# A change to a kernel

A Trainium2 kernel in raw Bass. Each change is traced through the code before it is run; then its result is given, and at the end why.

## The inputs

From the reference program:

~~~python
D_MODEL = 1024
BATCH = 1
SEQ = 1024
DEPTH = 2
GRID_W = 64
CTX_LEN = 256
N_EVEN = (DEPTH + 1) // 2
N_ODD = DEPTH // 2
EPS = 1e-6
CONV_W = 3
GLA_HEADS = 4
GLA_DK = 64
GLA_DV = 128
GLA_RANK = 16
GLA_TAU = 16.0
GLA_CHUNK = 64
GLA_QK = GLA_HEADS * GLA_DK
GLA_V = GLA_HEADS * GLA_DV
HY_WIDTH = 512
HY_EMB = 33
HY_BANDS = (HY_EMB - 1) // 2
HY_HIDDEN = 64
HY_FAST_DECAY = 0.3
HY_SLOW_DECAY = 1.5
HY_TARGET = 1e-2
EV_SPLIT = (GLA_QK, 2 * GLA_QK, 2 * GLA_QK + GLA_V, 2 * GLA_QK + 2 * GLA_V,
            2 * GLA_QK + 2 * GLA_V + GLA_RANK, 2 * GLA_QK + 2 * GLA_V + 2 * GLA_RANK)
EV_IN = 2 * GLA_QK + 2 * GLA_V + 2 * GLA_RANK + 3 * HY_WIDTH
EV_MIX = GLA_V + HY_WIDTH
SC_WIDTH = D_MODEL
N_GROUPS = 4
EXP_PER_GROUP = 8
N_EXPERTS = N_GROUPS * EXP_PER_GROUP
TOP_K = 2
D_EXPERT = 512
MOE_BLOCK = 128
kernel_name = 'hybrid_gla_hyena_shortconv_hmoe_dit'
~~~

The reference program's inputs, by name, type and shape:

~~~text
x: float32 [1, 1024, 1024]
c: float32 [1, 1024]
ctx: float32 [1, 256, 1024]
c_ctx: float32 [1024]
mod_w: float32 [2, 1024, 6144]
mod_b: float32 [2, 6144]
norm_mix: float32 [2, 1024]
norm_ffn: float32 [2, 1024]
norm_final: float32 [1024]
ev_w_in: float32 [1, 1024, 3104]
ev_w_out: float32 [1, 1024, 1024]
gla_wa_f: float32 [1, 16, 256]
gla_ba_f: float32 [1, 256]
gla_wa_b: float32 [1, 16, 256]
gla_ba_b: float32 [1, 256]
gla_norm: float32 [1, 128]
hy_conv_w: float32 [1, 3, 1536]
hy_conv_b: float32 [1, 1536]
hy_w1: float32 [1, 33, 64]
hy_b1: float32 [1, 64]
hy_f1: float32 [1, 64]
hy_w2: float32 [1, 64, 64]
hy_b2: float32 [1, 64]
hy_f2: float32 [1, 64]
hy_w3: float32 [1, 64, 1024]
hy_skip: float32 [1, 512]
od_w_in: float32 [1, 1024, 3072]
od_conv_w: float32 [1, 3, 1024]
od_w_out: float32 [1, 1024, 1024]
rt_w_grp: float32 [2, 1024, 4]
rt_b_grp: float32 [2, 4]
rt_w_exp: float32 [2, 1024, 32]
rt_b_exp: float32 [2, 32]
ex_w1: float32 [2, 32, 1024, 512]
ex_w3: float32 [2, 32, 1024, 512]
ex_w2: float32 [2, 32, 512, 1024]
~~~

## The kernel

This version passes the check below. Parts that the changes do not touch are left out, as marked.

~~~python
from contextlib import ExitStack
import concourse.bass as bass
import numpy as np
from concourse import mybir
F32 = mybir.dt.float32
I32 = mybir.dt.int32
ALU = mybir.AluOpType
ACT = mybir.ActivationFunctionType
AX = mybir.AxisListType
P = 128
D = 1024
SEQ = 1024
CTX = 256
DEPTH = 2
EPS = 1e-6
KC = D // P
TT = SEQ // P
CT = CTX // P
TOK = SEQ + CTX
HEADS, DK, DV, RANK = 4, 64, 128, 16
TAU = 16.0
CH = 64
NCH = SEQ // CH
# ... lines 24 to 28 left out
NG, EPG, NE, FE = 4, 8, 32, 512
# ... lines 30 to 32 left out
ASSIGN = 2 * SEQ
NJ = SEQ // P
CAP = 96
NP = NE * CAP // P
# ... lines 37 to 48 left out
K_ID, K_UT, K_IOTA, K_E64, K_J, K_TV, K_ONE, K_MASK, K_END = 0, 128, 256, 384, 416, 424, 432, 560, 816
def constants():
    cst = np.zeros((P, K_END), np.float32)
    p, c = np.arange(P)[:, None], np.arange(P)[None, :]
    cst[:, K_ID:K_ID + P] = p == c
    cst[:, K_UT:K_UT + P] = p < c
    cst[:, K_IOTA:K_IOTA + P] = c
    cst[:, K_E64:K_E64 + NE] = 64 - np.arange(NE)
    cst[:, K_J:K_J + NJ] = np.arange(NJ)
    cst[:, K_TV:K_TV + TT] = 2 * (np.arange(TT)[None, :] * P + p)
    cst[:, K_ONE:K_ONE + P] = 1.0
    same = (p // CH) == (c // CH)
    mask = np.stack([same & (p <= c), same & (p >= c)], 1).astype(np.int32)
    cst[:, K_MASK:K_END] = mask.reshape(P, 2 * P).view(np.float32)
    t = np.linspace(0.0, 1.0, SEQ, dtype=np.float32)
    pos = np.arange(SEQ, dtype=np.float32)
    nb = (EMB - 1) // 2
    bands = np.linspace(1e-4, nb - 1, nb, dtype=np.float32)
    ang = np.float32(2.0 * np.pi / SEQ) * pos[:, None] * bands[None]
# ... lines 68 to 73 left out
    w = np.pi * (2 * k[None, :] + 1) * np.arange(SEQ)[:, None] / 2048.0
    cs = np.stack([np.cos(w), np.sin(w)])
    fwd = cs.reshape(2, 2, P, 2, 2, KT, P).transpose(2, 5, 0, 4, 3, 1, 6)
    inv = (cs / 1024.0).reshape(2, SEQ // 4, 4, KT, P)[:, :, :, 0::2].transpose(4, 3, 0, 2, 1)
    return {
        "cst": cst, "zT": np.ascontiguousarray(z.T), "win": win,
# ... lines 80 to 82 left out
def build(nc, a, out):
    with ExitStack() as ctx:
# ... lines 85 to 89 left out
        cst = sb("constants", [P, K_END])
# ... lines 91 to 94 left out
        mod = sb("mod", [P, DEPTH, 6, KC])
        mod_ctx = sb("mod_ctx", [P, 2, KC])
        gain_x = sb("gain_x", [P, 2 * DEPTH + 1, KC])
# ... lines 98 to 110 left out
        def at(off, *dims):
            n = int(np.prod(dims))
            v = arena[:, off:off + n]
            if len(dims) == 2:
                return v.rearrange("p (a b) -> p a b", a=dims[0])
            if len(dims) == 3:
                return v.rearrange("p (a b c) -> p a b c", a=dims[0], b=dims[1])
            if len(dims) == 4:
                return v.rearrange("p (a b c d) -> p a b c d", a=dims[0], b=dims[1], c=dims[2])
            return v
        ps = ctx.enter_context(nc.psum_tensor("ps", [P, 8, 512], F32))
        def bank(b):
            return ps[:, b, :]
        ident = cst[:, K_ID:K_ID + P]
# ... lines 125 to 127 left out
        U = at(12288, KC, SEQ)
        UC = at(20480, KC, CTX)
        MIX = at(22528, KC, SEQ)
        HEAD_V = at(26624, TT + CT, GV)
        Q, K, KD = at(31744, SEQ), at(32768, TOK), at(34048, SEQ)
# ... lines 133 to 137 left out
        QP, KP = [at(43520, SEQ), at(1280, SEQ)], [at(44544, TOK), at(0, TOK)]
        HYP = [at(n, KC, P) for n in (2304, 21504, 40960)]
        X0C = at(4096, HC, SEQ)
        STAGE = [[X0C[:, 3], at(11264, SEQ)], [X0C[:, 3], at(11264, SEQ)],
                 [at(43520, SEQ), at(44544, SEQ)], [at(0, SEQ), at(1024, SEQ)]]
# ... lines 143 to 151 left out
        VX = at(8192, HC, SEQ)
        VTM = at(34816, 2, KT, HW)
        X1C = at(20480, SEQ)
        DFT = at(12288, KT, 2, 2, 4 * P)
        YF = at(12288, KT, 4, HW)
        IDFT = at(38912, 2, 2, SEQ)
# ... lines 158 to 162 left out
        PTMP = [at(20480, 2, HW), at(47104, 2, HW)]
# ... lines 164 to 172 left out
        ZT, ARG, TURNS, HH1 = at(47104, SEQ), at(46080, SEQ), at(45056, SEQ), at(44032, SEQ)
        HH2_EARLY, HH2, W3H = at(47104, SEQ), at(40960, SEQ), at(21504, SEQ)
# ... lines 175 to 177 left out
        H = at(38912, TT, D)
        GTM = at(20480, KC, SEQ)
        UQ = [[at(12288, KC, SEQ)[:, 4 * k:4 * k + 4, n * 512:(n + 1) * 512] for n in range(2)] for k in range(2)]
# ... lines 181 to 183 left out
        CGT = at(36864, 2, SEQ)
# ... lines 185 to 188 left out
        XG = at(24576, 2, D)
        XT = at(26624, 2, KC * P)
        YS = at(28672, 2, D)
        XN, VTT, SQ_OUT = at(12288, 2, D), at(14336, 2, KC * P), at(16384, 2, D)
# ... lines 193 to 198 left out
        OVER = at(33632, 2, NP - 1)
# ... lines 200 to 206 left out
        HOT0, RHS0 = at(18432, 2, TT, P), at(34592, 2, TT, NP)
# ... lines 208 to 211 left out
        SLOT_ROW = at(36272, NJ * NE).bitcast(I32)
        SLOT_TOK = at(36528, NJ * NE).bitcast(I32)
        ACTIVE_F = at(36784, NJ, NE)
        ACTIVE = at(37040, NJ * NE).bitcast(I32)
# ... lines 216 to 221 stand in the diff
        CY = at(24576, NCY, 2, D)
        GF = at(34816, D)
# ... lines 224 to 229 stand in the diff
        s_cin = sem("s_cin")
        s_x = sem("s_x")
        slab_full = [sem(f"slab_full{n}") for n in range(RING)]
# ... lines 233 to 322 left out
        hot_ready = sem("hot_ready")
        tab_mm = sem("tab_mm")
# ... lines 325 to 328 left out
        x_full = [sem(f"x_full{b}") for b in range(2)]
        x_T = sem("x_T")
        xt_ready = sem("xt_ready")
# ... lines 332 to 348 left out
        ov_xt = sem("ov_xt")
# ... lines 350 to 415 left out
        def halves_before(l, p):
            return 3 * NP * l + max(3 * p - 1, 0)
# ... lines 418 to 421 left out
        def _(sp):
# ... lines 423 to 436 left out
            def rows_in():
                sp.dma_start(cst[:], a["cst"]).then_inc(s_cin, 16)
                sp.dma_start(c_raw[:, 0], a["c"].rearrange("o (p j) -> p (o j)", j=KC)).then_inc(s_cin, 16)
                sp.dma_start(c_raw[:, 1], a["c_ctx"].rearrange("(p j) -> p j", j=KC)).then_inc(s_cin, 16)
            def moe_weights(l):
                srcs = [a["ex_w1"], a["ex_w3"], a["ex_w2"]]
                n0 = l * NP
                def weights(e, m, halves=(0, 1)):
                    for half in halves:
# ... lines 446 to 461 left out
                weights(0, 0)
                weights(1, 0)
# ... lines 464 to 470 stand in the diff
                weights(1, 2)
                for p in range(NP):
                    freed = [e + 2 for e in range(NE - 2) if last_pass(e) == p]
                    freed_down = [e + 2 for e in range(NE - 2) if last_pass(e) == p - 1]
                    if freed:
                        for m, mm in ((0, up_mm), (1, gate_mm)):
# ... lines 477 to 479 left out
                            sp.wait_ge(mm, n0 + p + 1)
                            for e in freed:
                                weights(e, m, (1,))
                    if freed_down:
# ... lines 484 to 486 left out
                        sp.wait_ge(y_mm, n0 + p)
                        for e in freed_down:
                            weights(e, 2, (1,))
            def moe_overflow(l):
                flag = sp.value_load(ANY[0:1, 0:1])
                with sp.If(flag > 0):
                    with sp.Fori(0, NJ) as t:
                        with sp.Fori(0, NE) as e:
                            n = t * NE + e
                            act_flag = sp.value_load(ACTIVE[0:1, bass.ds(n, 1)])
# ... lines 497 to 512 left out
            def combine(l):
                for b in range(2):
                    sp.wait_ge(y_out[b], 16 * (NP // 2) * (l + 1))
# ... lines 516 to 564 left out
            sp.dma_start(H, a["x"][0].rearrange("(i p) d -> p i d", p=P)).then_inc(tables_in, 16)
            for l in range(DEPTH):
# ... lines 567 to 582 left out
                sp.wait_ge(y_mm, NP * (l + 1))
# ... lines 584 to 586 left out
            for i in range(TT):
                sp.wait_ge(o_ready, i + 1)
                sp.dma_start(out[0, i * P:(i + 1) * P, :], H[:, i, :]).then_inc(s_out, 16)
            sp.wait_ge(s_out, 16 * TT)
        @block.gpsimd
        def _(pool):
# ... lines 593 to 630 left out
            def gates_out():
                pool.wait_ge(m_ready, NSEC)
                for l in range(DEPTH):
                    for g in range(2):
                        pool.dma_start(gate_rows[2 * l + g].rearrange("(p j) -> p j", j=KC), mod[:, l, 3 * g + 2])\
# ... lines 636 to 656 left out
            for t in range(2 * KT):
                pool.wait_ge(dif_ready, t + 1)
                nc.gpsimd.tensor_tensor(HDIF[:, t], HDIF[:, t], WIN[:, t], ALU.mult).then_inc(filt_win, 1)
# ... lines 660 to 670 stand in the diff
                if l or p >= 2:
                    pool.wait_ge(y_out[b], (l * NP + p - b) // 2 * 16)
                pool.indirect_dma_start(
                    rows_y, bass.IndirectOffsetOnAxis(ap=PASS_ROW[:, p:p + 1], axis=0), YS[:, b], None,
                    bounds_check=ASSIGN - 1, oob_is_err=False).then_inc(y_out[b], 16)
            def experts(l):
                for i in range(TT):
                    pool.wait_ge(xn_ready, norm_base[2 * l + 1] + i + 1)
                    pool.dma_start(rows_hn[i * P:(i + 1) * P], XN[:, i % 2]).then_inc(hn_out[i % 2], 16)
# ... lines 680 to 684 left out
                for p in range(NP):
                    if p + 4 < NP:
                        gather(l, p + 4)
                    scatter(l, p)
                for b in range(2):
                    pool.wait_ge(y_out[b], (NP // 2) * (l + 1) * 16)
            def overflow(l):
                pool.wait_ge(tab_ready, l + 1)
                flag = pool.value_load(ANY[0:1, 0:1])
                with pool.If(flag > 0):
                    pool.wait_ge(ov_tab, l + 1)
                    with pool.Fori(0, NOV) as n:
                        nc.gpsimd.tensor_copy(IDX_G[:, 2:3], SLOT_TOK[:, bass.ds(n, 1)]).then_inc(ov_idx, 1)
                        nc.gpsimd.tensor_copy(IDX_S[:, 2:3], SLOT_ROW[:, bass.ds(n, 1)]).then_inc(ov_idx, 1)
                        pool.wait_ge(ov_idx, (n + (l * NOV + 1)) * 2)
                        pool.sem_inc(waited, 1)
                        pool.indirect_dma_start(
                            XG[:, 0], None, rows_hn,
                            bass.IndirectOffsetOnAxis(ap=IDX_G[:, 2:3], axis=0),
                            bounds_check=SEQ - 1, oob_is_err=False).then_inc(ov_x[l], 16)
                        pool.wait_ge(ov_y, n + (l * NOV + 1))
                        pool.sem_inc(waited, 1)
                        pool.indirect_dma_start(
                            rows_y, bass.IndirectOffsetOnAxis(ap=IDX_S[:, 2:3], axis=0), YS[:, 0], None,
                            bounds_check=ASSIGN - 1, oob_is_err=False).then_inc(ov_out[l], 16)
# ... lines 710 to 725 left out
        def _(act):
# ... lines 727 to 741 left out
            def columns(n, target, tiles):
                l = n // 2
                for i in tiles:
                    act.wait_ge(xn_T, norm_base[n] + i + 1)
                    if i < TT:
                        g, b = gain_x[:, n], mod[:, l, 0]
                    else:
                        g, b = gain_x[:, 2 * DEPTH], mod_ctx[:, 0]
                    for j in range(KC // 2, KC):
                        ins = nc.scalar.activation(
                            target(i, j), bank(4 * (i % 2) + 1)[:, (j - 4) * P:(j - 3) * P], ACT.Identity,
# ... lines 753 to 773 left out
            def keep_gates(first, last):
                act.wait_ge(m_used, 2 * NSEC)
                for n in range(first, last):
# ... lines 777 to 792 left out
            def gla_head(h):
# ... lines 794 to 813 left out
                nc.scalar.activation(KD, BB[:, 0:SEQ], ACT.Exp, scale=-1.0 / TAU).then_inc(eb_ready, 1)
                act.wait_ge(er_ready, 3 * (h + 1))
                act.wait_ge(eb_ready, 2 * h + 1)
                nc.scalar.activation(BB[:, 0:SEQ], BB[:, 0:SEQ], ACT.Exp, scale=1.0 / TAU).then_inc(eb_ready, 1)
# ... lines 818 to 892 left out
            def squares(n, i):
# ... lines 894 to 896 left out
                nc.scalar.activation(at(32768, 2, D)[:, i % 2], H[:, i], ACT.Square, accum_out=ss[:, i:i + 1])\
# ... lines 898 to 901 left out
            def normed_rows_and_columns():
                def columns_of(i):
                    act.wait_ge(xn_T, norm_base[2] + i + 1)
                    for j in range(KC):
                        ins = nc.scalar.activation(
                            U[:, j, i * P:(i + 1) * P], bank(TURN_BANKS[i % 2][j // 4])[:, (j % 4) * P:(j % 4 + 1) * P],
                            ACT.Identity, scale=gain_x[:, 2, j:j + 1], bias=mod[:, 1, 0, j:j + 1])
# ... lines 909 to 917 left out
            def od_products():
                act.wait_ge(od_mm, 1)
                nc.scalar.activation(CGT[:, 0, 0:512], bank(0), ACT.Copy).then_inc(od_kept, 1)
                for g in range(1, 3 * NQ):
# ... lines 922 to 924 left out
                    for p, n, done in ((2, 0, 1), (1, 3, 2), (0, 2, 4)):
                        act.wait_ge(od_mm, od_before(g) + done)
# ... lines 927 to 931 left out
            def mix_and_route(l):
                n = 2 * l + 1
                nb, sb_ = norm_base[n], scale_base[n]
                def square(i):
# ... lines 936 to 938 left out
                    nc.scalar.activation(SQ_OUT[:, i % 2], H[:, i], ACT.Square, accum_out=ss[:, i:i + 1])\
# ... lines 940 to 942 left out
                    nc.scalar.activation(rstd[:, i:i + 1], rstd[:, i:i + 1], ACT.Sqrt).then_inc(root_ready, 1)
                def scaled(i):
# ... lines 945 to 952 stand in the diff
                    if i >= 2:
                        act.wait_ge(lg_mm, l * TT + i - 1)
# ... lines 955 to 963 left out
                act.wait_ge(gexp_in, 2 * l + 1)
                nc.scalar.activation(LGD, LGD, ACT.Exp).then_inc(gexp_out, 1)
# ... lines 966 to 975 stand in the diff
                    act.wait_ge(up_mm, l * NP + p + 1)
                    nc.scalar.activation(SL, bank(2), ACT.Silu).then_inc(sl_ready, 1)
                    act.wait_ge(h_T, l * NP + p + 1)
                    nc.scalar.activation(HT, bank(4), ACT.Copy).then_inc(ht_ready, 1)
            def overflow(l):
                flag = act.value_load(ANY[0:1, 0:1])
                with act.If(flag > 0):
                    with act.Fori(0, NOV) as n:
                        act_flag = act.value_load(ACTIVE[0:1, bass.ds(n, 1)])
# ... lines 985 to 1013 left out
        def _(pe):
            def slab_in(n):
                pe.wait_ge(slab_full[n % RING], 16 * slab_loads(n))
            def spare(n, b):
                for _ in range(n):
                    nc.tensor.matmul(bank(b)[:, 0:256], ident, cst[:, 0:256], start=True, stop=True)
# ... lines 1020 to 1025 left out
            def modulation():
# ... lines 1027 to 1029 left out
                nc.tensor.transpose(bank(4)[:, 0:N_ROWS], small_rows[:], ident[0:N_ROWS, 0:N_ROWS])\
                    .then_inc(rows_T, 1)
                for j in range(KC):
                    ins = nc.tensor.transpose(bank(0)[:, j * N_VEC:(j + 1) * N_VEC], VEC[:, j::KC],
                                              ident[0:N_VEC, 0:N_VEC])
                ins.then_inc(rows_T, 1)
                pe.wait_ge(silu_ready, 2)
                for n in range(NMOD):
# ... lines 1038 to 1046 left out
                    if n < NMOD - 1:
                        spare(4, 7)
# ... lines 1049 to 1051 left out
                    if n == 2:
                        fold(0)
                        spare(3, 7)
                fold(1)
            def late_columns(g):
# ... lines 1057 to 1059 left out
                for j in range(KC):
                    ins = nc.tensor.matmul(bank(7)[:, g * KC + j:g * KC + j + 1], ACC[:, g % 2, j * P:(j + 1) * P],
                                           cst[:, K_ONE:K_ONE + 1], start=True, stop=True)
                ins.then_inc(m_cols, 1)
            def transposes(n, i, xn):
# ... lines 1065 to 1068 left out
                for j in range(KC):
                    ins = nc.tensor.transpose(bank(4 * (i % 2) + j // 4)[:, (j % 4) * P:(j % 4 + 1) * P],
                                              xn[:, i % 2, j * P:(j + 1) * P], ident)
# ... lines 1072 to 1168 left out
            def gla_head(h):
# ... lines 1170 to 1176 left out
                for q in range(3):
                    for i in range(4 * q, min(4 * q + 4, TT + CT)):
                        ins = nc.tensor.transpose(bank(2 + q)[:, (i % 4) * P:(i % 4 + 1) * P],
                                                  T1[:, i * P:(i + 1) * P], ident)
# ... lines 1181 to 1203 left out
                for g in range(2):
# ... lines 1205 to 1211 left out
                    for i in range(4 * g, 4 * g + 4):
                        for c in range(2):
                            t0 = (2 * i + c) * CH
                            ins = nc.tensor.matmul(tile(4 + g, i)[c * CH:(c + 1) * CH], Q[:, t0:t0 + CH], ST[:, 2 * i + c],
# ... lines 1216 to 1225 left out
                for half in range(2):
                    for i in range(4 * half, 4 * half + 4):
                        ins = nc.tensor.transpose(bank(half)[:, (i % 4) * P:(i % 4 + 1) * P], OT[:, i], ident)
                    ins.then_inc(o_T, 1)
            def hyena_transposes(c):
# ... lines 1231 to 1240 left out
                for par in range(2):
                    for tc in range(KT):
                        ins = nc.tensor.transpose(bank(b + par)[:, tc * P:(tc + 1) * P],
                                                  VX[:, c, times(par, tc)], ident)
# ... lines 1245 to 1312 left out
            def mix_and_route(l, first, mixed):
                n = 2 * l + 1
                nb, t0 = norm_base[n], TT * l
                ones = cst[:, K_ONE:K_ONE + P]
# ... lines 1317 to 1329 left out
                def turn_rows(i):
# ... lines 1331 to 1337 left out
                    for j in range(KC):
                        ins = nc.tensor.transpose(bank(4 + j // 4)[:, (j % 4) * P:(j % 4 + 1) * P],
                                                  H[:, i, j::KC], ident)
                    ins.then_inc(xn_T, 1)
                def logits(i):
# ... lines 1343 to 1346 left out
                    else:
                        pe.wait_ge(placed, t0 + i)
# ... lines 1349 to 1353 left out
                def places(i):
                    pe.wait_ge(oh_ready, t0 + i + 1)
                    ins = nc.tensor.matmul(bank(6)[:, 64:64 + NE], cst[:, K_UT:K_UT + P], SUMOH[:, i * NE:(i + 1) * NE],
                                           start=True, stop=i == 0)
                    if i:
                        before = SUMOH[:, 0:NE] if i == 1 else RUN[:, i - 1]
# ... lines 1360 to 1366 stand in the diff
                    if i == TT - 1:
                        ins.then_inc(tab_mm, 1)
                for i in range(TT):
# ... lines 1370 to 1379 left out
                spare(2, 2)
                turn_rows(TT - 1)
                spare(4, 2)
                logits(TT - 1)
                table_of_rows(TT - 2)
                spare(12, 2)
                places(TT - 1)
# ... lines 1387 to 1392 stand in the diff
            def overflow_tables(l):
                for n in range(2 * TT):
                    pe.wait_ge(ov_hot, 2 * TT * l + n + 1)
# ... lines 1396 to 1402 left out
            def hidden_columns():
                for j in range(FC):
                    ins = nc.tensor.transpose(bank(4)[:, j * P:(j + 1) * P], HS[:, j * P:(j + 1) * P], ident)
                return ins
            def down(w, half):
                for j in range(FC):
                    ins = nc.tensor.matmul(bank(5 + half), HT[:, j * P:(j + 1) * P],
                                           w[:, j, half * 512:(half + 1) * 512],
                                           start=j == 0, stop=j == FC - 1)
# ... lines 1412 to 1425 stand in the diff
                def pass_up(p, m):
                    x = XT[:, p % 2].rearrange("p (j t) -> p j t", j=KC)
# ... lines 1428 to 1433 left out
                            ins.then_inc(half_mm, 1)
                    return ins
# ... lines 1436 to 1443 stand in the diff
                    hidden_columns().then_inc(h_T, 1)
                def pass_down(p):
                    pe.wait_ge(ht_ready, n0 + p + 1)
                    weights_in(p, 2)
                    if n0 + p:
                        pe.wait_ge(y_ready, 2 * (n0 + p))
                    for j in range(FC):
# ... lines 1451 to 1453 left out
                                                       w_slot(e % 2, 2, FC, D)[:, j, half * 512:(half + 1) * 512],
                                                       start=j == 0, stop=j == FC - 1)
# ... lines 1456 to 1462 stand in the diff
                    pass_ups(p)
                    if p:
# ... lines 1465 to 1468 left out
                spare(12, 0)
                pass_down(NP - 1)
            def overflow(l):
                flag = pe.value_load(ANY[0:1, 0:1])
                with pe.If(flag > 0):
                    overflow_tables(l)
                    with pe.Fori(0, NOV) as n:
                        act_flag = pe.value_load(ACTIVE[0:1, bass.ds(n, 1)])
# ... lines 1477 to 1484 stand in the diff
                                pe.wait_ge(ov_w[m], (n + (l * NOV + 1)) * 16)
                                up(2 + m, w_slot(0, m, KC, FE), XT[:, 0].rearrange("p (j t) -> p j t", j=KC))\
# ... lines 1487 to 1506 left out
            def shortconv():
                pe.wait_ge(ov_left, 5)
                def turn_rows(i):
# ... lines 1510 to 1513 left out
                    for j in range(KC):
                        ins = nc.tensor.transpose(bank(TURN_BANKS[i % 2][j // 4])[:, (j % 4) * P:(j % 4 + 1) * P],
                                                  XN2[:, i % 2, j * P:(j + 1) * P], ident)
# ... lines 1517 to 1547 left out
                spare(14, 0)
                for i in range(5):
                    turn_rows(i)
                    if i < 4:
                        spare(4, 0)
# ... lines 1553 to 1570 left out
                spare(11, 3)
# ... lines 1572 to 1579 left out
        def _(dve):
# ... lines 1581 to 1587 left out
            def link(ins):
                step(ins)
                settle()
# ... lines 1591 to 1615 left out
            def rows_to_columns():
                link(V.tensor_reduce(FOLD, ident.rearrange("p (g r) -> p r g", g=4)[:, 0:2], AX.X, ALU.add))
# ... lines 1618 to 1622 left out
            def modulation():
# ... lines 1624 to 1629 left out
                for s in range(2):
                    for r, dst in ((0, mod[:, 0, s]), (1, mod_ctx[:, s])):
# ... lines 1632 to 1634 left out
                gain(0, mod[:, 0, 1], V_NMIX)
# ... lines 1636 to 1638 left out
            def gain(n, scale, v):
                step(V.scalar_tensor_tensor(out=gain_x[:, n], in0=scale, scalar=1.0, in1=vec_cols[:, :, v],
# ... lines 1641 to 1653 left out
            def late_modulation():
                def columns_in(g):
                    l, s = SECTIONS[g]
                    dve.wait_ge(m_cols, g + 1)
                    V.tensor_tensor(mod[:, l, s], bank(7)[:, g * KC:(g + 1) * KC], vec_cols[:, :, 6 * l + s], ALU.add)\
# ... lines 1659 to 1687 left out
                for l in range(DEPTH):
                    if l:
                        gain(2 * l, mod[:, l, 1], V_NMIX + l)
                    gain(2 * l + 1, mod[:, l, 4], V_NFFN + l)
                settle()
            dve.wait_ge(s_cin, 48)
            for k in range(2):
                step(V.tensor_scalar(row_number[:, k], cst[:, K_TV:K_TV + TT], float(k) - FAR, None, ALU.add))
            rows_to_columns()
            norm(0, X0, at(41984, 2, D),
                 lambda i, j: U[:, j, i * P:(i + 1) * P] if i < TT else UC[:, j, (i - TT) * P:(i - TT + 1) * P],
                 lambda i, j: gain_x[:, 0 if i < TT else 2 * DEPTH, j:j + 1],
                 lambda i, j: mod[:, 0, 0, j:j + 1] if i < TT else mod_ctx[:, 0, j:j + 1], modulation)
# ... lines 1701 to 1713 left out
            def gla_head(h):
# ... lines 1715 to 1732 left out
                V.tensor_tensor(KD, K[:, 0:SEQ], KD, ALU.mult).then_inc(kr_ready, 1)
                dve.wait_ge(eb_ready, 2 * h + 2)
                dve.wait_ge(dup_act, 2 * (h + 1))
                V.tensor_tensor(Q, Q, BB[:, 0:SEQ], ALU.mult).then_inc(kr_ready, 1)
# ... lines 1737 to 1747 left out
                last = [0, 0]
                for n in range(NCC + NCH - 1):
                    for d, r in ((0, fw), (1, bw)):
# ... lines 1751 to 1753 left out
                        if n == 0:
                            last[d] = step(V.tensor_copy(dst, ds(c, r)))
                            continue
                        src = (SCTX if n < NCC else ST[:, c])[r]
                        settle(last[d])
                        last[d] = step(V.scalar_tensor_tensor(out=dst, in0=src, scalar=decay[r, c:c + 1],
# ... lines 1760 to 1763 left out
                for g in range(2):
                    dve.wait_ge(a_mm, 2 * h + g + 1)
                    mask = cst[:, K_MASK:K_END].bitcast(I32).rearrange("p (a b) -> p a b", a=2)
# ... lines 1767 to 1785 left out
            def conv(dst, src, w0, bias):
# ... lines 1787 to 1790 left out
                link(V.scalar_tensor_tensor(out=dst[:, 1:], in0=src[:, 0:SEQ - 1], scalar=w0(0), in1=dst[:, 1:],
                                            op0=ALU.mult, op1=ALU.add))
                return V.scalar_tensor_tensor(out=dst[:, 0:SEQ - 1], in0=src[:, 1:], scalar=w0(2),
                                              in1=dst[:, 0:SEQ - 1], op0=ALU.mult, op1=ALU.add)
# ... lines 1795 to 1837 left out
            for g in range(2):
                for q in (0, 2, 4, 6):
                    even, odd = USUM[g][q], USUM[g][q + 1]
                    held = UHELD[q] if g else even
                    done = 16 + 8 * g + q
# ... lines 1843 to 1845 left out
                    else:
                        dve.wait_ge(butterfly, done + 1)
# ... lines 1848 to 1850 left out
            for kt in range(KT):
# ... lines 1852 to 1861 left out
                for row, second, op in ((0, 0, ALU.subtract), (2, 2, ALU.add)):
                    t0, t1 = (PTMP[row // 2][:, q] for q in range(2))
                    step(V.tensor_tensor(y[:, row + 1], u[0], w[:, second], ALU.mult))
                    step(V.tensor_tensor(y[:, row], u[2], w[:, 2 - second], ALU.mult))
                    n = step(V.tensor_tensor(t0, u[1], w[:, second + 1], ALU.mult))
# ... lines 1867 to 1870 left out
                    link(V.tensor_tensor(t0, t0, t1, op))
                    step(V.tensor_tensor(y[:, row], y[:, row + 1], t0, ALU.add))
                    ins = V.tensor_tensor(y[:, row + 1], y[:, row + 1], t0, ALU.subtract)
# ... lines 1874 to 1888 left out
            for c in range(HC):
                for par in range(2):
                    n = 2 * c + par
                    dve.wait_ge(idft_mm, n + 1)
                    sl = slice(par, SEQ - 1 + par, 2)
# ... lines 1894 to 1900 left out
            def mix_and_route(l, tmp):
                n = 2 * l + 1
                nb, rb, t0 = norm_base[n], root_base[n], TT * l
                hots = HOTS_OF.rearrange("p (k t e) -> p k t e", k=2, t=TT)
                dve.wait_ge(gate_in, 32 * (l + 1))
                dve.wait_ge(small_in, SMALL0 + 64 * l)
# ... lines 1907 to 1912 stand in the diff
                    m = 2 * i + half
                    dve.wait_ge(out_mm, 2 * TT * l + m + 1)
                    cs = slice(half * 512, (half + 1) * 512)
                    link(V.tensor_tensor(tmp[:, half], bank(m % 4), gates[:, 0, cs], ALU.mult))
                    V.tensor_tensor(H[:, i, cs], H[:, i, cs], tmp[:, half], ALU.add).then_inc(h_ready, 1)
# ... lines 1918 to 1925 left out
                def columns_of(i):
# ... lines 1927 to 1929 left out
                    if i >= 2:
                        dve.wait_ge(lg_mm, t0 + i - 1)
                    V.tensor_copy(VTT[:, i % 2, 0:512], bank(4)).then_inc(u_ready, 1)
                def first_of(dst, values, top, n_of, key, best, value=None):
                    link(V.scalar_tensor_tensor(out=key, in0=values, scalar=top, in1=cst[:, K_E64:K_E64 + n_of],
# ... lines 1935 to 1938 left out
                def route(i):
# ... lines 1940 to 1943 left out
                    dve.wait_ge(lg_mm, t0 + i + 1)
# ... lines 1945 to 1964 left out
                def place(i):
# ... lines 1966 to 1970 left out
                    dve.wait_ge(placed, t0 + i + 1)
# ... lines 1972 to 1975 left out
                    shape = [P, 2, NP - 1]
                    link(V.scalar_tensor_tensor(
                        out=OVER, in0=slot.unsqueeze(2).to_broadcast(shape), scalar=1.0 / P,
                        in1=cst[:, K_IOTA + 1:K_IOTA + NP].unsqueeze(1).to_broadcast(shape),
                        op0=ALU.mult, op1=ALU.is_ge))
                    link(V.tensor_reduce(pass_, OVER, AX.X, ALU.add))
                    for k in range(2):
                        step(V.tensor_scalar(RHS0[:, k, i], cst[:, K_IOTA:K_IOTA + NP], PASS_OF[:, k, i:i + 1],
# ... lines 1984 to 1987 left out
                    link(V.tensor_tensor(HOT0[:, :, i], cst[:, K_IOTA:K_IOTA + P].unsqueeze(1).to_broadcast(shape),
                                         slot.unsqueeze(2).to_broadcast(shape), ALU.is_equal))
                    dve.sem_inc(hot_ready, 1)
# ... lines 1991 to 2006 left out
                route(TT - 1)
                V.tensor_tensor(LGD, LG[:, :, 0:NG], SC[:, 0].unsqueeze(2).to_broadcast([P, TT, NG]), ALU.subtract)\
# ... lines 2009 to 2016 stand in the diff
                    step(V.tensor_scalar(ACTIVE_F[:, j], bank(4)[:, 0:NE], float(CAP + P * j), None, ALU.is_gt))
                settle()
# ... lines 2019 to 2034 left out
            def overflow_tables(l):
                for b in range(2):
                    dve.wait_ge(y_out[b], 16 * (NP // 2) * (l + 1))
# ... lines 2038 to 2040 left out
                link(V.tensor_tensor(OVER_ALL, slot.unsqueeze(2).to_broadcast(shape),
                                     cst[:, K_J:K_J + NJ].unsqueeze(1).to_broadcast(shape), ALU.is_ge))
# ... lines 2043 to 2047 left out
                for n in range(2 * TT):
# ... lines 2049 to 2051 left out
                    step(V.tensor_scalar(HOT[:, k], cst[:, K_IOTA:K_IOTA + P], SC[:, 12 + k, i:i + 1], None,
                                         ALU.is_equal))
                    step(V.tensor_scalar(JEQ[:, k], cst[:, K_J:K_J + NJ], SC[:, 10 + k, i:i + 1], None, ALU.is_equal))
# ... lines 2055 to 2058 left out
                                         OV[:, k].unsqueeze(1).to_broadcast(shape), ALU.mult))
                    settle()
                    dve.sem_inc(ov_hot, 1)
# ... lines 2062 to 2082 stand in the diff
                    hidden().then_inc(hs_ready, 1)
                def pass_rows(p):
                    b = p % 2
                    if n0 + p >= 2:
                        dve.wait_ge(y_out[b], (n0 + p - b) // 2 * 16)
                    for half in range(2):
                        cs = slice(half * 512, (half + 1) * 512)
                        dve.wait_ge(y_mm, n0 + p + 1)
                        V.tensor_tensor(YS[:, b, cs], bank(5 + half), gates[:, 1, cs], ALU.mult).then_inc(y_ready, 1)
                x_cols(0)
                for p in range(NP):
                    if p + 1 < NP:
# ... lines 2095 to 2098 left out
                pass_rows(NP - 1)
            def overflow(l):
# ... lines 2101 to 2103 left out
                with dve.If(flag > 0):
                    overflow_tables(l)
                    with dve.Fori(0, NOV) as n:
# ... lines 2107 to 2113 stand in the diff
                            dve.wait_ge(ov_ymm, n + (l * NOV + 1))
                            for half in range(2):
                                cs = slice(half * 512, (half + 1) * 512)
# ... lines 2117 to 2120 left out
                        with dve.Else():
                            for s in (ov_xt, ov_hs, ov_y):
                                dve.sem_inc(s, 1)
                with dve.Else():
# ... lines 2125 to 2127 left out
                    dve.sem_inc(ov_xt, NOV)
# ... lines 2129 to 2131 left out
            def add_rows(l, i, between):
                dve.wait_ge(cy_full[i % NCY], 16 * (l * TT // NCY + i // NCY + 1))
                link(V.scalar_tensor_tensor(out=H[:, i], in0=CY[:, i % NCY, 0], scalar=GATE[:, 0, i:i + 1],
                                            in1=H[:, i], op0=ALU.mult, op1=ALU.add))
                between()
                V.scalar_tensor_tensor(out=H[:, i], in0=CY[:, i % NCY, 1], scalar=GATE[:, 1, i:i + 1],
                                       in1=H[:, i], op0=ALU.mult, op1=ALU.add).then_inc(cy_used, 1)
# ... lines 2139 to 2141 left out
            def combine_and_turn():
                def scaled(i):
# ... lines 2144 to 2147 left out
                    V.tensor_scalar(XN2[:, i % 2].rearrange("t (c p) -> t p c", p=P),
                                    H[:, i].rearrange("t (p c) -> t p c", c=KC),
# ... lines 2150 to 2157 left out
            def combine_and_finish():
                for i in range(TT + 1):
# ... lines 2160 to 2163 left out
                    if i:
# ... lines 2165 to 2168 left out
                        V.scalar_tensor_tensor(out=H[:, i - 1], in0=H[:, i - 1], scalar=rstd[:, i - 1:i], in1=GF,
                                               op0=ALU.mult, op1=ALU.mult).then_inc(o_ready, 1)
            def shortconv():
# ... lines 2172 to 2194 left out
                def plain_outputs():
                    for n in range(1, 4):
                        m, half = (1, 0, 1)[n - 1], (0, 1, 1)[n - 1]
                        dve.wait_ge(od_mm, n + 1)
                        last = step(V.tensor_copy(CGT[:, m, half * 512:(half + 1) * 512], bank(2 * m + half)))
                    settle(last)
                    dve.sem_inc(od_done, 1)
                def outputs(g):
# ... lines 2203 to 2212 left out
                    for i, (x, m, half, done) in enumerate(((bank(b + 3), 0, 1, 5), (p7, 1, 1, 5), (bank(b + 2), 1, 0, 6))):
                        dst = out[:, m, half * 512:(half + 1) * 512]
                        dve.wait_ge(od_mm, od_before(g) + done)
# ... lines 2216 to 2257 left out
def kernel(**inputs):
# ... lines 2259 to 2266 left out
    out = nc.dram_tensor("out_0_dram", (1, SEQ, D), F32, kind="ExternalOutput").ap()
# ... lines 2268 to 2270 left out
~~~

## The check

Each version is built for the chip and then run in the instruction-level simulator with its race detector on. The run must end, and the outputs must be finite and agree with the reference within bounds. A version can fail by a data race, a semaphore race, a deadlock, NaN or inf, wrong values, a read of memory that it has not written, or a refusal by the build. The simulator fills memory that was never written with NaN and refuses most reads of bytes that still belong to an earlier tile.

## Change 1, to the kernel above

~~~diff
--- before.py
+++ after.py
@@ -216,6 +216,8 @@
         ANY_F, ANY = at(37296, 4), at(37300, 4).bitcast(I32)
         GATE, PASS_F = at(37376, 2, TT), at(37376 + NP, NP)
         PASS_ROW, PASS_TOK = at(37376 + 2 * NP, NP).bitcast(I32), at(37376 + 3 * NP, NP).bitcast(I32)
+        TOK_F, PIECE_F = at(37472, NP), at(37504, 4 * NP)
+        PIECE, QUARTER = at(37600, 4 * NP).bitcast(I32), at(37696, 1)
         OVER_ALL = at(28672, 2 * TT, NJ)
         IDX_G = at(37304, 4).bitcast(I32)
         IDX_S = at(37308, 4).bitcast(I32)
@@ -224,6 +226,7 @@
         XN2, TURN_BANKS = at(20480, 2, D), ((6, 7), (1, 3))
         rows_hn = nc.dram_tensor("normed_rows", (SEQ, D), F32, kind="Internal").ap()
         filter_hidden = nc.dram_tensor("filter_hidden", (HID, SEQ), F32, kind="Internal").ap()
+        row_pieces = rows_hn.rearrange("s (g f) -> (s g) f", g=4)
         rows_y = nc.dram_tensor("expert_rows", (ASSIGN, D), F32, kind="Internal").ap()
         gate_rows = nc.dram_tensor("gate_rows", (2 * DEPTH, D), F32, kind="Internal").ap()
         s_rows = sem("s_rows")
@@ -464,7 +467,7 @@
                 sp.wait_ge(lg_mm, TT * (l + 1))
                 sp.wait_ge(hn_out[0], 16 * (TT // 2) * (l + 1))
                 sp.wait_ge(hn_out[1], 16 * (TT // 2) * (l + 1))
-                sp.wait_ge(x_full[0], 16 * (l * NP // 2 + 1))
+                sp.wait_ge(x_full[0], 64 * (l * NP // 2 + 1))
                 weights(0, 2 if l else 1)
                 weights(1, 1)
                 sp.wait_ge(tab_ready, l + 1)
@@ -660,11 +663,13 @@
             def gather(l, p):
                 b = p % 2
                 if p >= 2:
-                    pool.wait_ge(x_T, 2 * (l * NP + p - 1))
-                    pool.wait_ge(x_full[b], (l * NP + p - b) // 2 * 16)
-                pool.indirect_dma_start(
-                    XG[:, b], None, rows_hn, bass.IndirectOffsetOnAxis(ap=PASS_TOK[:, p:p + 1], axis=0),
-                    bounds_check=SEQ - 1, oob_is_err=False).then_inc(x_full[b], 16)
+                    pool.wait_ge(x_T, l * NP + p - 1)
+                    pool.wait_ge(x_full[b], (l * NP + p - b) // 2 * 64)
+                for t in range(4):
+                    pool.indirect_dma_start(
+                        XG[:, b, t * 256:(t + 1) * 256], None, row_pieces,
+                        bass.IndirectOffsetOnAxis(ap=PIECE[:, t * NP + p:t * NP + p + 1], axis=0),
+                        bounds_check=4 * SEQ - 1, oob_is_err=False).then_inc(x_full[b], 16)
             def scatter(l, p):
                 b = p % 2
                 pool.wait_ge(y_ready, 2 * (l * NP + p + 1))
@@ -945,8 +950,8 @@
                     act.wait_ge(ms_ready, sb_ + 2 * i + 2)
                     if i >= 2:
                         act.wait_ge(hn_out[i % 2], 16 * (l * (TT // 2) + i // 2))
-                    nc.scalar.activation(XN[:, i % 2].rearrange("t (c p) -> t p c", p=P),
-                                         H[:, i].rearrange("t (p c) -> t p c", c=KC), ACT.Identity,
+                    nc.scalar.activation(XN[:, i % 2].rearrange("t (g c r) -> t g c r", g=4, c=KC),
+                                         H[:, i].rearrange("t (g r c) -> t g c r", g=4, c=KC), ACT.Identity,
                                          scale=rstd[:, i:i + 1]).then_inc(xn_ready, 1)
                 def columns_of(i):
                     act.wait_ge(xn_T, nb + i + 1)
@@ -966,10 +971,10 @@
                 act.wait_ge(gexp_in, 2 * l + 2)
                 nc.scalar.activation(SC[:, 4], SC[:, 4], ACT.Exp).then_inc(gexp_out, 1)
             def experts(l):
-                act.wait_ge(x_T, 2 * (l * NP + 1))
+                act.wait_ge(x_T, l * NP + 1)
                 for j in range(KC // 2, KC):
                     ins = nc.scalar.activation(
-                        XT[:, 0, j * P:(j + 1) * P], bank(1)[:, (j - 4) * P:(j - 3) * P], ACT.Identity,
+                        XT[:, 0, j * P:(j + 1) * P], XT[:, 0, j * P:(j + 1) * P], ACT.Identity,
                         scale=gain_x[:, 2 * l + 1, j:j + 1], bias=mod[:, l, 3, j:j + 1])
                 ins.then_inc(xt_ready, 1)
                 for p in range(NP):
@@ -1360,7 +1365,7 @@
                         ins = nc.tensor.matmul(bank(6)[:, 64:64 + NE], ones, before, start=False, stop=True)
                     ins.then_inc(pos_mm, 1)
                 def table_of_rows(i):
-                    pe.wait_ge(hot_ready, t0 + i + 1)
+                    pe.wait_ge(hot_ready, t0 + l + i + 1)
                     for k in range(2):
                         ins = nc.tensor.matmul(bank(7)[:, 0:NP], HOT0[:, k, i], RHS0[:, k, i],
                                                start=i == 0 and k == 0, stop=i == TT - 1 and k == 1)
@@ -1387,6 +1392,13 @@
                 nc.tensor.matmul(bank(4)[:, 0:NE], ones, RUN[:, TT - 1], start=True, stop=True).then_inc(pos_mm, 1)
                 spare(4, 2)
                 table_of_rows(TT - 1)
+                spare(3, 2)
+                pe.wait_ge(hot_ready, t0 + l + TT + 1)
+                for t in range(4):
+                    for g in range(4):
+                        ins = nc.tensor.matmul(bank(7)[32 * g:32 * g + 32, (4 + t) * NP:(5 + t) * NP],
+                                               ident[:, 32 * t:32 * t + 32], TOK_F, start=True, stop=True)
+                ins.then_inc(tab_mm, 1)
                 spare(14, 2)
             pe.wait_ge(hmix_ready, 2 * HC)
             mix_and_route(0, (L0_OUT + 1, L0_OUT), MIX)
@@ -1412,14 +1424,6 @@
                 return ins
             def experts(l):
                 n0 = l * NP
-                def turn(p):
-                    b = p % 2
-                    pe.wait_ge(x_full[b], (n0 + p - b + 2) // 2 * 16)
-                    for j in range(KC):
-                        ins = nc.tensor.transpose(bank(j // 4)[:, (j % 4) * P:(j % 4 + 1) * P],
-                                                  XG[:, b, j * P:(j + 1) * P], ident)
-                        if j % 4 == 3:
-                            ins.then_inc(x_T, 1)
                 def weights_in(p, m):
                     for e in experts_of(p):
                         pe.wait_ge(w_full[e % 2][m], (l * NE + e - e % 2 + 2) // 2 * 32)
@@ -1436,8 +1440,6 @@
                 def pass_ups(p):
                     pe.wait_ge(xt_ready, 2 * (n0 + p + 1))
                     pass_up(p, 0).then_inc(up_mm, 1)
-                    if p + 1 < NP:
-                        turn(p + 1)
                     pass_up(p, 1).then_inc(gate_mm, 1)
                 def turn_hidden(p):
                     pe.wait_ge(hs_ready, n0 + p + 1)
@@ -1456,7 +1458,6 @@
                         if j == 1:
                             ins.then_inc(half_mm, 1)
                     ins.then_inc(y_mm, 1)
-                turn(0)
                 pe.wait_ge(h_ready, 2 * TT * (l + 1))
                 spare(5, 2)
                 for p in range(NP):
@@ -1477,8 +1478,10 @@
                         with pe.If(act_flag > 0):
                             pe.wait_ge(ov_x[l], (n + 1) * 16)
                             for j in range(KC):
-                                ins = nc.tensor.transpose(bank(j // 4)[:, (j % 4) * P:(j % 4 + 1) * P],
-                                                          XG[:, 0, j * P:(j + 1) * P], ident)
+                                for g in range(4):
+                                    ins = nc.tensor.matmul(
+                                        bank(j // 4)[32 * g:32 * g + 32, (j % 4) * P:(j % 4 + 1) * P],
+                                        XG[:, 0, g * 256 + j * 32:g * 256 + j * 32 + 32], ident, start=True, stop=True)
                             ins.then_inc(ov_xT, 1)
                             pe.wait_ge(ov_xt, n + (l * NOV + 1))
                             for m in range(2):
@@ -1907,6 +1910,11 @@
                 shape = [P, KC, NG + NE]
                 if l == 0:
                     settle()
+                twice = cst[:, K_TV:K_TV + 1]
+                link(V.tensor_scalar(QUARTER, twice, P / 2.0, None, ALU.is_ge))
+                for q in range(2, 4):
+                    link(V.scalar_tensor_tensor(out=QUARTER, in0=twice, scalar=q * P / 2.0, in1=QUARTER,
+                                                op0=ALU.is_ge, op1=ALU.add))
                 link(V.tensor_tensor(SHIFTED, w_router[:], mod[:, l, 3].unsqueeze(2).to_broadcast(shape), ALU.mult))
                 link(V.tensor_tensor(w_router[:], w_router[:], gain_x[:, n].unsqueeze(2).to_broadcast(shape), ALU.mult))
                 def residual(i, half):
@@ -2009,8 +2017,13 @@
                     .then_inc(gexp_in, 1)
                 V.tensor_tensor(SC[:, 4], SC[:, 2], SC[:, 1], ALU.subtract).then_inc(gexp_in, 1)
                 place(TT - 1)
-                dve.wait_ge(tab_mm, l + 1)
+                dve.wait_ge(tab_mm, 2 * l + 1)
                 rows_out(bank(7)[:, 0:NP], PASS_F, PASS_ROW, PASS_TOK)
+                V.tensor_copy(TOK_F, PASS_TOK).then_inc(hot_ready, 1)
+                dve.wait_ge(tab_mm, 2 * l + 2)
+                link(V.tensor_scalar(PIECE_F, bank(7)[:, 4 * NP:8 * NP], 4.0, QUARTER,
+                                     ALU.mult, ALU.add))
+                link(V.tensor_copy(PIECE, PIECE_F))
                 dve.sem_inc(row_ready, 1)
                 dve.wait_ge(pos_mm, (l + 1) * (TT + 1))
                 for j in range(NJ):
@@ -2062,21 +2075,31 @@
                 dve.wait_ge(ov_tmm, 2 * TT * (l + 1))
                 rows_out(bank(3)[:, 0:NJ * NE], SLOT_F, SLOT_ROW, SLOT_TOK)
                 dve.sem_inc(ov_tab, 1)
-            def columns_of_x(l, b, done, halves, last=KC):
-                for j in range(last):
+            def columns_of_x(l, b, done):
+                for j in range(KC):
                     ins = V.tensor_scalar(XT[:, b, j * P:(j + 1) * P],
                                           bank(j // 4)[:, (j % 4) * P:(j % 4 + 1) * P],
                                           gain_x[:, 2 * l + 1, j:j + 1], mod[:, l, 3, j:j + 1], ALU.mult, ALU.add)
-                    if j % 4 == 3 and halves or j == KC - 1:
-                        ins.then_inc(done, 1)
+                ins.then_inc(done, 1)
             def hidden():
                 return V.tensor_tensor(HS.rearrange("t (c p) -> t p c", p=P), SL.rearrange("t (p c) -> t p c", c=FC),
                                        bank(3).rearrange("t (p c) -> t p c", c=FC), ALU.mult)
             def experts(l):
                 n0 = l * NP
                 def x_cols(p):
-                    dve.wait_ge(x_T, 2 * (n0 + p + 1) - (p == 0))
-                    columns_of_x(l, p % 2, xt_ready, True, KC if p else KC // 2)
+                    b = p % 2
+                    dve.wait_ge(x_full[b], (n0 + p - b + 2) // 2 * 64)
+                    for t in range(4):
+                        ins = V.transpose(XT[:, b].rearrange("p (j t) -> p j t", j=KC)[:, :, 32 * t:32 * t + 32],
+                                          XG[:, b, t * 256:(t + 1) * 256].rearrange("p (j r) -> p j r", j=KC))
+                    ins.then_inc(x_T, 1)
+                    dve.wait_ge(x_T, n0 + p + 1)
+                    for j in range(KC if p else KC // 2):
+                        x = XT[:, b, j * P:(j + 1) * P]
+                        ins = V.tensor_scalar(x, x, gain_x[:, 2 * l + 1, j:j + 1], mod[:, l, 3, j:j + 1],
+                                              ALU.mult, ALU.add)
+                        if j % 4 == 3:
+                            ins.then_inc(xt_ready, 1)
                 def pass_hidden(p):
                     dve.wait_ge(sl_ready, n0 + p + 1)
                     dve.wait_ge(gate_mm, n0 + p + 1)
@@ -2107,7 +2130,7 @@
                         act_flag = dve.value_load(ACTIVE[0:1, bass.ds(n, 1)])
                         with dve.If(act_flag > 0):
                             dve.wait_ge(ov_xT, n + (l * NOV + 1))
-                            columns_of_x(l, 0, ov_xt, False)
+                            columns_of_x(l, 0, ov_xt)
                             dve.wait_ge(ov_sl, n + (l * NOV + 1))
                             dve.wait_ge(ov_up, n * 2 + (l * NOV * 2 + 2))
                             hidden().then_inc(ov_hs, 1)
~~~

### Trace

1. Hunks in order.
 - Arena names TOK_F, PIECE_F, PIECE, QUARTER are added from 37472, and a `row_pieces` view of `rows_hn`.
 - SP's wait on `x_full[0]` counts 64 per gather.
 - `gather` becomes four quarter-row DMAs indexed by PIECE; its `x_T` count falls to one per pass.
 - ACT writes XN in order (g c r); in `experts` it scales XT[:, 0] in place instead of reading bank 1.
 - PE: `hot_ready` counts nine per layer; 16 small matmuls go into bank 7 with a second `tab_mm`; `turn` is removed; the overflow transposes become matmuls.
 - DVE: QUARTER, TOK_F and PIECE are computed; `x_cols` waits on `x_full`, transposes XG into XT and scales in place.

2. Space. NP = 32*96/128 = 24. PASS_TOK ends at 37448+24 = 37472. TOK_F is 37472..37504, of which 24 words are used. PIECE_F is 37504..37600, PIECE 37600..37696, and QUARTER is one word at 37696. H starts at 38912. CGT (36864..38912) and VTM are earlier-phase names over the same words, and every one of the new names is written again in each layer. Some names in the left-out lines cannot be checked for overlap.

3. QUARTER. `twice` is 2p; the tests 2p >= 64, 128 and 192 add up to p // 32. The three instructions are linked, so the in-place sum is settled.

4. Index layout. Feature f = 8p + c with p = 32g + r. XN[g*256 + c*32 + r] = H[g*256 + r*8 + c]. The bank 7 matmul gives out[32g+m, t*24+n] = TOK_F[32t+m, n], so PIECE is 4*tok + g for slot 32t+m. XG[32g+m, t*256 + j*32 + r] then holds feature 8(32g+r)+j of that slot. A 32x32 block transpose, the form the Trainium skill's VectorE page gives for the DVE, puts it in XT[32g+r, j, 32t+m]. That is the layout `pass_up` expects. Bound 4*SEQ-1 rejects exactly the pieces of tokens that SEQ-1 rejected. The overflow matmul gives out[32g+r, slot] = XG[slot, g*256+j*32+r], which also agrees.

5. Table semaphores. `hot_ready` gains eight from `place` and one from TOK_F, so layer l starts at 9l = t0 + l. `table_of_rows(7)` waits for 9l+8 and the new matmuls for 9l+9. `tab_mm` reaches 2l+1 after the table and 2l+2 after the last of the 16. DVE waits for the first, copies TOK_F, then waits for the second, so there is no cycle.
 PE rewrites bank 7 only after the TOK_F copy, which follows `rows_out`'s read. Each of the 16 is a complete group in its own columns; clearing bits in the bank loses no finished data.

6. Gather counts. For l=0, p=2, b=0: `x_T >= 1` and `x_full[0] >= 64`. For p=23: `x_T >= 22`, that is, passes 0..21 transposed, and `x_full[1] >= 704` = 11*64. Each wait asks for the full total of all DMAs issued on that semaphore, so no partial count can meet it. `x_T` sits on the fourth transpose, and DVE is a strict FIFO.

7. Waits lost with `turn`. Formerly `x_T` came from PE, after `pass_up(p-1, 0)`, so it also told DVE that pass p-2 had finished with XT[p % 2]. Is that reuse still ordered? `pass_hidden(p-1)` waits `gate_mm >= n0+p`. If the left-out loop body calls `x_cols(p+1)` and then `pass_hidden(p)`, the write of XT for pass p+1 follows the gate matmul of pass p-1. That covers the data reuse.

8. The same removal and `xt_ready`. PE waits `pe.wait_ge(xt_ready, 2 * (n0 + p + 1))`. For p=0, l=0 the threshold is 2. The intended increments are one from DVE (`if j % 4 == 3` at j=3, since the loop stops at KC//2) and one from ACT's `ins.then_inc(xt_ready, 1)` after chunks 4..7.
 Can anything else count? `x_cols(1)` runs on DVE with b=1, increments at j=3 and again at j=7.
 What holds it back in the old code: `x_T >= 2*(n0+2)`, produced by `turn(1)`, which PE issued after `pass_up(0, 0)`, itself behind `xt_ready >= 2`. ACT's increment was thus already counted.
 In the new code `x_cols(1)` waits `x_full[1] >= 64`, raised by `gather(l, 1)`. For p < 2 that gather has no wait on `x_T` or on ACT in its printed body. The other wait, `x_T >= n0 + 2`, is met by DVE's own transposes. Neither depends on ACT or PE.

9. Running it by hand: DVE finishes the four transposes of pass 0 (`x_T`=1), then chunks 0..3 (`xt_ready`=1). ACT wakes at `x_T`=1 and has four activations to do. DVE goes on to pass 1 if `x_full[1]` is 64: four transposes, then four scalings, and `xt_ready` becomes 2. If ACT is not done by then, PE starts pass 0 reading XT[:, 0] chunks 4..7 that ACT is still rewriting in place.
 With usual speeds ACT's four 128-column activations probably finish before DVE's extra eight instructions, so values may well come out right. No printed line makes that order certain: the threshold 2 can be met by DVE+ACT or DVE+DVE. Pass 0 of layer 1 (threshold 50) has the same form. The left-out lines after `if p + 1 < NP:` have room for the call and the two pass helpers; an added wait there is not visible, and the diff does not touch them.

10. In-place scaling elsewhere. DVE waits on its own `x_T` before rereading XT, and ACT waits on it too. DVE and ACT touch disjoint chunks in pass 0. XT overlaps MIX in the arena, but the gathers follow `row_ready`, long after `out_mm` let DVE finish the residual.

11. Weighing. Layout, table counts and the DMA waits agree. The single fault found is the `xt_ready` wait of pass 0, which increments of pass 1 can satisfy in place of ACT's. It exists in the ordering whatever the timing, and a checker of semaphore order is expected to report it before wrong bytes are seen. The accompanying data race on XT[:, 0] is only possible on slower ACT schedules, so it ranks second.

Verdict before the run: it fails with a semaphore race (chance of passing: 24 in 100).

### Result

The version failed with a semaphore race.

~~~text
SemaphoreRace: DVE (I-13851) increments semaphore 215:xt_ready from 2 to 3 and is not ordered after PE (I-5237)'s wait for it >= 2, which can be met by Activation (I-2720) (incremented it to 2) and also by this update: on hardware the wait may pass after either.
~~~

## Trying a fix

Steps 8 and 9: the update from 2 to 3 is `x_cols(1)`'s first increment on DVE; Activation's 1 to 2 is the one PE's pass 0 needs. DVE must count both pass-0 increments before adding any; one wait in `x_cols` also serves layer 1, threshold 50.

~~~diff
--- before.py
+++ after.py
@@ -2095,4 +2095,6 @@
                     ins.then_inc(x_T, 1)
                     dve.wait_ge(x_T, n0 + p + 1)
+                    if p:
+                        dve.wait_ge(xt_ready, 2 * (n0 + p))
                     for j in range(KC if p else KC // 2):
                         x = XT[:, b, j * P:(j + 1) * P]
~~~

DVE's move from 2 to 3 now follows both increments that PE counted. Activation needs only `x_T` at `n0 + 1`, raised by `x_cols(0)`, so there is no cycle; for later passes DVE already made the awaited increments. The main risk is a second fault in parts the run had not reached: buffer reuse in the left-out pass loop, or the new arena names over `CGT` in layer 1. Steps 4 to 7 make that less likely. Chance of passing: 82 in 100.

The patched version passed the check.

The pass confirms that the wait orders pass 1's increments behind Activation's, though the patched version was not run on a chip. It cures the fault and gives up the overlap of DVE's pass-1 scaling with ACT's of pass 0. "DVE must count both pass-0 increments before adding any" is too strong: it adds one of them itself, and a separate semaphore for ACT's chunks, awaited by PE, would also serve.

## Why change 1 failed

A wait for at least a count is safe only if each increment outside that count that could satisfy it in place of a counted one is ordered after the wait or after the increments that it counted.

Before the change, `x_cols(1)` waited for `x_T` from `turn(p + 1)`, which PE issued behind its own `xt_ready` wait. A chip could be harmed: with ACT late, PE would read chunks of `XT[:, 0]` still unscaled (not run); the Trainium skill's architecture overview says engines synchronize only through semaphores.

The trace in hindsight. Steps 8 and 9 decided it, and they hold. The recounted numbers hold too: 50 for layer 1's pass 0, 22 and 704 for the gather of p = 23, arena words up to 37696.

Step 5's "in its own columns" is wrong in one detail: for each `t` the four matmuls write the same columns of bank 7, in four different quadrants (`32 * g:32 * g + 32`). Its conclusion that no finished data is lost still holds.

Step 7 rested on the left-out loop body after `if p + 1 < NP:`, and step 9 left open an unseen wait there; the result settles that no such wait ordered the two. Step 10's `row_ready` wait of the gathers is also not printed. The data race on `XT[:, 0]` that step 11 ranked second is closed in the patched version by the same wait: PE's count of 2 now includes ACT's increment.

To carry over. When the producer of a semaphore moves from one engine to another, list every increment on the counters it used to hold back. Check that a later pass of one producer cannot supply the count a consumer expects from a second producer.
